# A change to a kernel

A Trainium2 kernel in Tile. Each change is traced through the code before it is run; then its result is given, and at the end why.

## The inputs

From the reference program:

~~~python
D_MODEL = 1024
BATCH = 1
SEQ = 2048
DEPTH = 1
DEC_BATCH = 8
DEC_SEQ = 8
PAST_LEN = 8192
PAGE_SIZE = 128
HEAD_DIM = 64
ATTN_WIDTH = D_MODEL // 2
N_HEADS = ATTN_WIDTH // HEAD_DIM
N_KV_HEADS = N_HEADS // 4
GROUP = N_HEADS // N_KV_HEADS
KV_WIDTH = N_KV_HEADS * HEAD_DIM
WINDOW = 128
BLOCK = WINDOW
POOL_WIDTH = D_MODEL - ATTN_WIDTH
POOL_WINDOWS = (2, 4, 8, 16)
N_POOL_GROUPS = len(POOL_WINDOWS)
POOL_GROUP_WIDTH = POOL_WIDTH // N_POOL_GROUPS
POOL_HIST = max(POOL_WINDOWS) - 1
IN_WIDTH = ATTN_WIDTH + 2 * KV_WIDTH + POOL_WIDTH
N_MEM = 256
N_CROSS_HEADS = 4
CROSS_HEAD_DIM = D_MODEL // N_CROSS_HEADS
D_FF = 4 * D_MODEL
RMS_EPS = 1e-5
NEG_INF = -1e30
kernel_name = 'hymba_swa_sink_pool_memxattn_step'
_drawn_inputs = setup_inputs
def setup_inputs(seed: int = 0) -> dict:
    key = jax.random.key(seed)
    ks = jax.random.split(key, 26)
    f32 = jnp.float32
    def nrm(k, shape, scale=1.0):
        return jax.random.normal(k, shape, f32) * scale
    def gain(k, shape):
        return 1.0 + 0.05 * jax.random.normal(k, shape, f32)
    return {
        'x_prompt': nrm(ks[0], (BATCH, SEQ, D_MODEL)),
        'x_sample': nrm(ks[1], (DEC_BATCH, DEC_SEQ, D_MODEL)),
        'cache_win_k': nrm(ks[2], (DEPTH, DEC_BATCH, WINDOW, N_KV_HEADS, HEAD_DIM)),
        'cache_win_v': nrm(ks[3], (DEPTH, DEC_BATCH, WINDOW, N_KV_HEADS, HEAD_DIM)),
        'state_pool': nrm(ks[4], (DEPTH, DEC_BATCH, POOL_HIST, POOL_WIDTH)),
        'cache_mem_k': nrm(ks[5], (DEPTH, DEC_BATCH, N_MEM, N_CROSS_HEADS, CROSS_HEAD_DIM)),
        'cache_mem_v': nrm(ks[6], (DEPTH, DEC_BATCH, N_MEM, N_CROSS_HEADS, CROSS_HEAD_DIM)),
        'mem_prompt': nrm(ks[7], (BATCH, N_MEM, D_MODEL)),
        'g_mix': gain(ks[8], (DEPTH, D_MODEL)),
        'w_in': nrm(ks[9], (DEPTH, D_MODEL, IN_WIDTH), D_MODEL ** -0.5),
        'attn_sinks': nrm(ks[10], (DEPTH, N_HEADS)),
        'w_pool': nrm(ks[11], (DEPTH, N_POOL_GROUPS, POOL_GROUP_WIDTH, POOL_GROUP_WIDTH), POOL_GROUP_WIDTH ** -0.5),
        'pool_scale': gain(ks[12], (DEPTH, POOL_WIDTH)),
        'w_out': nrm(ks[13], (DEPTH, D_MODEL, D_MODEL), D_MODEL ** -0.5),
        'g_cross': gain(ks[14], (DEPTH, D_MODEL)),
        'g_mem': gain(ks[15], (DEPTH, D_MODEL)),
        'w_cq': nrm(ks[16], (DEPTH, D_MODEL, D_MODEL), D_MODEL ** -0.5),
        'w_ck': nrm(ks[17], (DEPTH, D_MODEL, D_MODEL), D_MODEL ** -0.5),
        'w_cv': nrm(ks[18], (DEPTH, D_MODEL, D_MODEL), D_MODEL ** -0.5),
        'w_co': nrm(ks[19], (DEPTH, D_MODEL, D_MODEL), D_MODEL ** -0.5),
        'g_ffn': gain(ks[20], (DEPTH, D_MODEL)),
        'w_up': nrm(ks[21], (DEPTH, D_MODEL, D_FF), D_MODEL ** -0.5),
        'w_down': nrm(ks[22], (DEPTH, D_FF, D_MODEL), D_FF ** -0.5),
        'g_final': gain(ks[23], (D_MODEL,)),
    }
def setup_inputs(seed=0):
    import zlib
    import numpy as np
    out = dict(_drawn_inputs(seed))
    spreads = {}
    factors = {'g_cross': 8.0}
    for name, (base, spread) in spreads.items():
        noise = np.random.default_rng([zlib.crc32(name.encode()), seed]).standard_normal(out[name].shape)
        drawn = base * np.exp(spread * noise) if base else spread * noise
        out[name] = __import__('jax').numpy.asarray(drawn.astype(out[name].dtype))
    for name, factor in factors.items():
        out[name] = (out[name] * factor).astype(out[name].dtype)
    return out
~~~

## The kernel

This version passes the check below. Parts that the changes do not touch are left out, as marked.

~~~python
from collections import deque
from contextlib import ExitStack
import concourse.bass as bass
import concourse.tile as tile
from concourse import mybir
from concourse.masks import make_identity
from concourse._compat import with_exitstack
F32 = mybir.dt.float32
F32R = mybir.dt.float32r
AF = mybir.ActivationFunctionType
ALU = mybir.AluOpType
P = 128
NB = 384
SEQ = 2048
NTOK = SEQ + 64
EPS = 1e-5
NEG = -1e30
SLOPE = [2.0 ** -(h + 1) for h in range(8)]
POOLW = (2, 4, 8, 16)
SBLOCKS = [
    [(0, 384, 0), (384, 384, 0)],
    [(768, 384, 0), (1152, 384, 0)],
    [(1536, 256, 0), (1792, 256, 64)],
]
V_GMIX, V_GMEM, V_GCROSS, V_GFFN, V_GFINAL = 0, 8, 16, 24, 32
V_PSC, V_SINK, V_SINKS = 40, 44, 52
V_N = 54
C_D, C_DS, C_RC, C_QSC, C_SLS = 0, 256, 640, 704, 708
C_N = 710
ST0 = [0, 768, 1536]
STN = [768, 768, 576]
WIX = {3: 0, 7: 1, 2: 2, 4: 3, 5: 4, 6: 5, 1: 6}
ORD = (2, 4, 5, 3, 1, 7, 6)
ORDU = (2, 4, 5, 1, 3, 7, 6)
MT = 704
MH = 352
NSEG = 3
class Slots:
    def __init__(self, tiles):
        self.free = deque(tiles)
        self.ids = {id(t) for t in tiles}
    def add(self, tiles):
        self.ids |= {id(t) for t in tiles}
        self.free.extend(tiles)
    def take(self, tiles):
        gone = {id(t) for t in tiles}
        left = [t for t in self.free if id(t) not in gone]
        assert len(left) == len(self.free) - len(tiles)
        self.free = deque(left)
    def get(self):
        return self.free.popleft()
    def put(self, *ts):
        for t in ts:
            assert id(t) in self.ids
            self.free.append(t)
@with_exitstack
def kernel_body(ctx: ExitStack, tc: tile.TileContext, io, nW=10, nT=6):
    nc = tc.nc
    pool = ctx.enter_context(tc.tile_pool(name="sb", bufs=1))
    drp = ctx.enter_context(tc.tile_pool(name="dr", bufs=1, space=bass.MemoryType.DRAM))
    def sb(name, cols, dt=F32):
        return pool.tile([P, cols], dt, name=name, tag=name)
    ACTT = [sb(f"act{i}", 4 * NB, F32R) for i in range(16)]
    ACTS = Slots(ACTT)
    WS = Slots([sb(f"w{i}", 1024, F32R) for i in range(nW)])
    FB = [sb(f"fb{i}", 3072) for i in range(2)]
    FH = [[FB[h][:, 1024 * i:1024 * i + 1024] for i in range(3)] for h in range(2)]
    FS = Slots(FH[1] + FH[0])
    CP = [sb(f"cp{i}", 512) for i in range(2)]
    nmc = [0]
    def mc_tile(dt):
        nmc[0] += 1
        return pool.tile([P, 3584], dt, name=f"mc{nmc[0]}", tag="mc")
    ph1 = ctx.enter_context(ExitStack())
    XT = [sb(f"x{i}", 3136) for i in range(2)]
    wo_s = drp.tile([8, P, 1024], F32, name="wo_s", tag="wo_s")
    win_s = drp.tile([10, P, 1024], F32, name="win_s", tag="win_s")
    us_s = drp.tile([8, 7, P, 1024], F32, name="us_s", tag="us_s")
    ds_s = drp.tile([7, 7, P, 1024], F32, name="ds_s", tag="ds_s")
    dn_s = drp.tile([4, P, 1024], F32, name="dn_s", tag="dn_s")
    a_s = drp.tile([2, 4, P, 1024], F32, name="a_s", tag="a_s")
    b_s = drp.tile([8, P, 1024], F32, name="b_s", tag="b_s")
    xq = drp.tile([8, P, NTOK], F32, name="xq", tag="xq")
    hq = drp.tile([8, P, NTOK], F32, name="hq", tag="hq")
# ... lines 85 to 97 left out
    VS = Slots([vt[:, 256 * i:256 * i + 256] for i in range(4)])
    st = Slots([sb(f"st{i}", 20) for i in range(6)])
    psp = ph1.enter_context(tc.tile_pool(name="ps", bufs=1, space=bass.MemoryType.PSUM))
    MM = Slots([psp.tile([P, 512], F32, name=f"mm{i}", tag=f"mm{i}") for i in range(4)])
    AUX = Slots([psp.tile([P, 512], F32, name=f"aux{i}", tag=f"aux{i}") for i in range(4)])
    tsp = ph1.enter_context(tc.tile_pool(name="ts", bufs=1))
    TS = Slots([tsp.tile([P, 400], F32, name=f"t{i}", tag=f"t{i}") for i in range(nT)])
    nc.scalar.preload_act_table_set("natural_log_exp_and_others")
    D_ap = cst[:, C_D:C_D + 256]
    def f32(ap):
        return ap.bitcast(F32)
    def rnd(ps, hi, lo, scale=None):
        if scale is None:
            nc.scalar.copy(hi, ps)
            nc.vector.tensor_tensor(lo, ps, f32(hi), ALU.subtract)
        else:
            nc.scalar.activation(hi, ps, AF.Copy, scale=scale)
            nc.vector.scalar_tensor_tensor(lo, ps, scale, f32(hi), ALU.mult, ALU.subtract)
    def k4(t, n=NB):
        return t[:, 0:4 * NB].rearrange("p (k n) -> p k n", n=NB)[:, :, 0:n]
    def w8(t):
        return t[:].rearrange("p (k c) -> p k c", c=P)
    def mm3(ps, ks, Wh, Wl, Hh, Hl, first=True, final=True):
        last = len(ks) - 1
        for i, k in enumerate(ks):
            nc.tensor.matmul(ps, Wh(k), Hh(k), start=first and i == 0, stop=False)
            nc.tensor.matmul(ps, Wh(k), Hl(k), start=False, stop=False)
            nc.tensor.matmul(ps, Wl(k), Hh(k), start=False, stop=final and i == last)
    class Stream:
        def __init__(self):
            self.items = deque()
            self.ready = deque()
            self.resW = 0
            self.resF = 0
        def add(self, key, *raw, eng=None, ext=False):
            self.items.append((key, raw, eng or nc.vector, ext))
        def emit(self):
# ... lines 135 to 139 left out
            w = 1024 // len(raw)
            for i, src in enumerate(raw):
                nc.sync.dma_start(r[:, w * i:w * i + w], src)
            nc.scalar.copy(th[:], r[:, 0:1024])
            eng.tensor_tensor(tl[:], r[:, 0:1024], f32(th[:]), ALU.subtract)
# ... lines 145 to 147 left out
        def pump(self):
            while self.items and len(WS.free) - 2 >= self.resW and len(self.ready) < 5:
                if self.items[0][3] and len(FS.free) - 1 < self.resF:
                    break
                self.emit()
        def next(self, key):
            if not self.ready:
                self.emit()
            k, th, tl = self.ready.popleft()
            assert k == key, (k, key)
            self.pump()
            return th, tl
    S = Stream()
    CIN = (0, 1, 2, 3, 4, 5, 6, 8, 7, 9)
    FINC, N1W, N1Q = 2, 4, 4
    N1C = ("ck", 4)
    LW = (0, 6, 6)
# ... lines 165 to 187 left out
    for j in range(NSEG):
        for g in range(9):
# ... lines 190 to 192 left out
            if 0 < g < 8:
                for i in ORD:
                    S.add(("ds", j, g - 1, i), ds_s[g - 1, WIX[i]], eng=nc.gpsimd if i in (5, 1) else None)
            if g == 8:
                for c in range(4):
                    S.add(("dn", j, c), dn_s[c])
    class Norm:
        def __init__(self, n, x, on_pe=False):
            self.n, self.x, self.on_pe = n, x, on_pe
            self.acc = None
            self.pm = AUX.get() if on_pe else None
        def sq(self, k, eng=None):
# ... lines 205 to 216 left out
            else:
                t = TS.get()
                nc.scalar.activation(t[:, 0:n], self.x(k), AF.Square)
                nc.gpsimd.tensor_tensor(self.acc[:, 0:n], self.acc[:, 0:n], t[:, 0:n], ALU.add)
                TS.put(t)
        def fin(self):
# ... lines 223 to 237 left out
        def apply(self, g, hi, lo, piece=8):
            n = self.n
            for k in range(8):
                if k and k % piece == 0:
                    yield
                t = TS.get()
                nc.vector.scalar_tensor_tensor(t[:, 0:n], self.x(k), vec[:, g + k:g + k + 1], self.r[:, 0:n], ALU.mult, ALU.mult)
                nc.scalar.copy(hi(k), t[:, 0:n])
                eng = nc.vector if k % 2 == 0 else nc.gpsimd
                eng.tensor_tensor(lo(k), t[:, 0:n], f32(hi(k)), ALU.subtract)
                TS.put(t)
            TS.put(self.r)
    class Act:
        def __init__(self, n):
            self.n = n
            self.h = [ACTS.get(), ACTS.get()]
            self.l = [ACTS.get(), ACTS.get()]
        def hi(self, k, c0=0, c1=None):
            return k4(self.h[k // 4])[:, k % 4, c0:self.n if c1 is None else c1]
        def lo(self, k, c0=0, c1=None):
            return k4(self.l[k // 4])[:, k % 4, c0:self.n if c1 is None else c1]
        def free(self):
            ACTS.put(*self.h, *self.l)
            self.h = self.l = None
    class Blk:
        pass
    def order(nch, head, tail):
        out = []
        for lo_, hi_, outer in ((0, head, True), (head, nch - tail, False), (nch - tail, nch, True)):
            if outer:
                out += [(c, b) for b in (0, 1) for c in range(lo_, hi_)]
            else:
                out += [(c, b) for c in range(lo_, hi_) for b in (0, 1)]
        return out
# ... lines 272 to 300 left out
    RW = 5
    DEF, DEFF = (1, 1), (2, 2)
    PIECE = ((2, 2), (4, 4), (4, 4))
    def flush(all_=False):
        for x in list(later):
            x[0] -= 1
            if all_ or x[0] <= 0:
                later.remove(x)
                g = x[1]()
                if g is None:
                    continue
                if all_:
                    run(g)
                elif next(g, 1) is None:
                    later.append([1, lambda g=g: g])
    def run(g):
        for _ in g:
            pass
    def mix(a, b, ra, rb):
        ea = eb = False
        while not (ea and eb):
            for _ in range(ra):
                if next(a, 1) == 1:
                    ea = True
            for _ in range(rb):
                if next(b, 1) == 1:
                    eb = True
    def put_fold(ps, dsts):
        o = FS.get()
        nc.scalar.copy(o[:, 0:512], ps)
        for dst, src in dsts(o):
            nc.sync.dma_start(dst, src)
        FS.put(o)
    def prep_fold():
        wpr = WS.get()
        nc.sync.dma_start(cst[:], io["cst"])
        wp = FS.get()
        nc.sync.dma_start(wp[:, 0:512], io["wpool"])
        for g in range(4):
            c, sc = slice(P * g, P * g + P), vec[:, V_PSC + g:V_PSC + g + 1]
            nc.scalar.activation(wpr[:, c], wp[:, c], AF.Copy, scale=sc)
            nc.vector.scalar_tensor_tensor(wpr[:, 512 + P * g:640 + P * g], wp[:, c], sc, f32(wpr[:, c]), ALU.mult, ALU.subtract)
        FS.put(wp)
        return wpr
    def fold(g, wpr):
        th, tl = S.next(("wop", g))
        for eh in range(2):
            ps = MM.get()
            mm3(ps[:], [0], lambda k: wpr[:, P * g:P * g + P], lambda k: wpr[:, 512 + P * g:512 + P * g + P],
                lambda k: th[:, 512 * eh:512 * eh + 512], lambda k: tl[:, 512 * eh:512 * eh + 512])
            put_fold(ps[:], lambda o: [(wo_s[4 * eh:4 * eh + 4, :, 512 + P * g:640 + P * g].rearrange("e p c -> p e c"),
                                        o[:, 0:512].rearrange("p (e c) -> p e c", c=P))])
            MM.put(ps)
        WS.put(th, tl)
        if g == 3:
            WS.put(wpr)
    def prologue():
# ... lines 358 to 360 left out
        mem = lambda k: mx[k // 4][:, 256 * (k % 4):256 * (k % 4 + 1)]
        nc.sync.dma_start(vec[:], io["vec"])
        S.emit()
        hm = Act(256)
        nm = Norm(256, mem)
        for i in range(2):
            nc.sync.dma_start(mx[i][:, 0:1024], io["mem"][:, 1024 * i:1024 * (i + 1)])
            for k in range(4 * i, 4 * i + 4):
                g = vec[:, V_GMEM + k:V_GMEM + k + 1]
# ... lines 370 to 374 left out
        S.pump()
        def evac(a, dst, c, ps):
            t = TS.get()
            nc.vector.tensor_tensor(t[:, 0:256], ps[:, 0:256], nm.r[:, 0:256], ALU.mult)
            MM.put(ps)
            nc.sync.dma_start(dst[:, 256 * c:256 * (c + 1)], t[:, 0:256])
            rnd(t[:, 0:256], a.hi(c), a.lo(c))
            TS.put(t)
        pend, outs = [], []
        for name, dst in (("ck", io["mk"]), ("cv", io["mv"])):
            a = Act(256)
            outs.append(a)
            for c in range(8):
# ... lines 388 to 390 left out
                WS.put(th, tl)
                pend.append((a, dst, c, ps))
                if name == "ck" and c == FINC:
                    nm.fin()
# ... lines 395 to 430 left out
    def xrow(s, k, a, z):
        o = k % 4 * STN[s]
        return XT[k // 4][:, o + a:o + z]
    def in_x(s):
        return io["x"][:, 8 * ST0[s]:8 * (ST0[s] + STN[s])].rearrange("p (k t) -> p k t", t=STN[s])
    def make_blks(s):
        blks = []
        off = 0
        for b, (t0, npr, ns) in enumerate(SBLOCKS[s]):
            bl = Blk()
            bl.s, bl.b, bl.t0, bl.np, bl.ns, bl.n, bl.off = s, b, t0, npr, ns, npr + ns, off
            off += npr
            bl.x = (lambda bl: lambda k, c0=0, c1=None: xrow(s, k, bl.off + c0, bl.off + (bl.n if c1 is None else c1)))(bl)
            blks.append(bl)
        return blks
    def norm1_load(bl):
# ... lines 447 to 451 left out
        else:
# ... lines 453 to 455 left out
            for i in range(2):
                nc.sync.dma_start(fb[:, 4 * i * n:4 * (i + 1) * n].rearrange("p (k t) -> p k t", t=n),
                                  in_x(bl.s)[:, 4 * i:4 * i + 4, bl.off:bl.off + n])
            bl.nm = Norm(n, lambda k: fb[:, n * k:n * k + n])
    def norm1_rest(bl):
        bl.h1 = Act(bl.n)
        yield from bl.nm.apply(V_GMIX, bl.h1.hi, bl.h1.lo, PIECE[0][bl.b])
        FS.put(*bl.xs)
    def norm1(bl, wait=2):
        norm1_load(bl)
        for k in range(8):
            bl.nm.sq(k)
        def rest():
            bl.nm.fin()
            yield from norm1_rest(bl)
        later.append([wait, rest])
    def load_x(bl):
        T = STN[bl.s]
        for i in range(2):
            nc.sync.dma_start(XT[i][:, 0:4 * T].rearrange("p (k t) -> p k t", t=T)[:, :, bl.off:bl.off + bl.n],
                              in_x(bl.s)[:, 4 * i:4 * i + 4, bl.off:bl.off + bl.n])
    def superblock(s, blks, nxt):
# ... lines 478 to 482 left out
        for kv in range(2):
            for hl in range(2):
                i = 2 * kv + hl
                if s > 0:
                    nc.gpsimd.tensor_copy(kz[kv][hl][:, 0:P], f32(kcar[:, i * P:i * P + P]))
        v32 = FS.get()
        for bl in blks:
# ... lines 490 to 493 left out
        if last:
# ... lines 495 to 498 left out
            for i in range(2):
                nc.sync.dma_start(cvs[i][:, 0:1024], io["cvz"][:, 1024 * i:1024 * (i + 1)])
            cvz = [c[:, 0:1024].rearrange("p (b v s) -> p b v s", b=4, v=2) for c in cvs]
            smt = TS.get()
            kS = smt[:, 0:128].rearrange("p (v t) -> p v t", t=64)
            vS = smt[:, 128:384].rearrange("p (v t) -> p v t", t=P)
            nc.gpsimd.memset(smt[:, 0:384], 0.0)
            qf = TS.get()
        def in_evac(c, b, ps):
            bl = blks[b]
            n = bl.n
            if c == 0:
                for kv in range(2):
# ... lines 512 to 518 left out
                    if b == 1 and not last:
                        for hl in range(2):
                            i = 2 * kv + hl
                            nc.gpsimd.tensor_copy(kcar[:, i * P:i * P + P], f32(kz[kv][hl][:, P + npt - P:P + npt]))
                if smp is bl:
                    t = TS.get()
                    nc.vector.tensor_copy(t[:, 0:192], ps[:, bl.np - P:n])
                    nc.sync.dma_start(io["wkp"], t[:, 0:P])
                    nc.sync.dma_start(io["wks"][:, :, 120:128], t[:, P:192].rearrange("p (b t) -> p b t", t=8))
                    for kv in range(2):
                        r = slice(64 * kv, 64 * kv + 64)
                        nc.gpsimd.tensor_copy(kS[r, kv, :], t[r, P:192])
                        nc.sync.dma_start(io["wks"][r, :, 0:120], ckz[r, :, kv, 8:P])
                    TS.put(t)
            elif c == 1:
                nc.vector.tensor_copy(v32[:, bl.off:bl.off + n], ps[:, 0:n])
                if smp is bl:
                    nc.sync.dma_start(io["wvp"], v32[:, npt - P:npt])
            elif c < 6:
                j = c - 2
                if last and (c, b) == (2, 0):
                    nc.sync.dma_start(X0[:, 4 * uw:4 * uw + 736].rearrange("p (x t) -> p x t", t=23)[:, :, 0:15], io["spool"].rearrange("p (x t) -> p x t", t=15))
                    nc.sync.dma_start(X1[:, 0:2048], io["ckz"])
                    nc.gpsimd.memset(X1[:, 2048:3136], 0.0)
                for kv in range(2):
                    r = slice(64 * kv, 64 * kv + 64)
# ... lines 545 to 557 left out
            else:
                g = c - 6
                if b == 0:
                    nc.gpsimd.tensor_copy(uext[:, g, 0:15], ucar_v[:, g, :])
                nc.scalar.copy(uext[:, g, 15 + bl.off:15 + bl.off + bl.np], ps[:, 0:bl.np])
                if smp is bl:
                    nc.scalar.copy(us[:, g, :, 15:23], ps[:, bl.np:n].rearrange("p (b t) -> p b t", t=8))
                if b == 1:
                    nc.gpsimd.tensor_copy(ucar_v[:, g, :], uext[:, g, npt:npt + 15])
                    if last and c == CIN[-1]:
                        nc.sync.dma_start(io["poolp"], ucar[:, 0:60])
                pool_mix(g, bl)
        DSC = (1,)
        late = []
        def tick(all_=False):
            for x in list(late):
                x[0] -= 1
                if x[0] <= 0 or all_:
                    late.remove(x)
                    x[1]()
        def pool_mix(g, bl):
# ... lines 579 to 581 left out
            L = n + w - 1
            step = 1
            prev = None
            while step < w:
                t = TS.get()
                L -= step
                nc.gpsimd.tensor_tensor(t[:, 0:L], src[:, step:step + L], src[:, 0:L], ALU.add)
                if prev is not None:
                    TS.put(prev)
# ... lines 591 to 594 left out
        def pool_fin(g, bl, src, prev):
# ... lines 596 to 601 left out
            if bl.t0 == 0:
                rc = cst[:, C_RC + 16 * g:C_RC + 16 * g + 16]
                nc.gpsimd.tensor_tensor(dt[:, 0:16], src[:, 0:16], rc, ALU.mult)
                nc.gpsimd.tensor_tensor(dt[:, 0:16], dt[:, 0:16], ucur[:, 0:16], ALU.subtract)
            TS.put(prev)
            if bl.ns:
                src = us[:, g, :, 16 - w:23]
                L = 8 + w - 1
                step = 1
                prev = None
                while step < w:
                    t = TS.get()
                    L -= step
                    tv = t[:, 0:8 * L].rearrange("p (b t) -> p b t", t=L)
                    nc.gpsimd.tensor_tensor(tv, src[:, :, step:step + L], src[:, :, 0:L], ALU.add)
                    if prev is not None:
                        TS.put(prev)
# ... lines 619 to 626 left out
            if bl.ns and g == CIN[-1] - 6:
                t = FS.get()
                nc.scalar.copy(t[:, 0:480].rearrange("p (x t) -> p x t", t=15), X0[:, 4 * uw:4 * uw + 736].rearrange("p (x t) -> p x t", t=23)[:, :, 8:23])
                nc.sync.dma_start(io["pools"], t[:, 0:480])
                FS.put(t)
        def make_v(so):
            pv = AUX.get()
            nc.tensor.transpose(pv[:, 0:P], v32[:, so:so + P], ident[:])
            v = VS.get()
            src = pv[:, 0:P].rearrange("p (a d) -> p a d", d=64)
            hi = v[:, 0:256].rearrange("p (a x) -> p a x", x=64)[:, 0:4:3, :]
            lo = v[:, 64:192].rearrange("p (a x) -> p a x", x=64)
            rnd(src, hi, lo)
            AUX.put(pv)
            return v
# ... lines 642 to 671 left out
        def attn_exp(u):
            t, k0 = u.st, u.t.k0
            for j in range(4):
                e = u.Lv[:, j, k0:256]
                nc.scalar.activation(e, e, AF.Exp, bias=t[:, 4 + j:5 + j], accum_out=t[:, 8 + j:9 + j])
            nc.scalar.activation(t[:, 12:16], t[:, 12:16], AF.Exp)
        def attn_nrm(u):
            t, k0 = u.st, u.t.k0
            nc.vector.tensor_tensor(t[:, 12:16], t[:, 12:16], t[:, 8:12], ALU.add)
            nc.vector.reciprocal(t[:, 16:20], t[:, 12:16])
            for j in range(4):
                e = u.Lv[:, j, k0:256]
                eng = nc.vector if j in DSC else nc.gpsimd
                eng.tensor_scalar(e, e, t[:, 16 + j:17 + j], 1.0, ALU.mult, ALU.mult)
            st.put(t)
# ... lines 687 to 699 left out
        def attn_pv(u):
# ... lines 701 to 705 left out
            po = MM.get()
            for i, (kb, pt, src) in enumerate(u.pts):
                v = (tl.v if kb == 1 else vprev_)[:, P * kv:P * kv + P]
                nc.tensor.matmul(po[:], v, pt[:, 0:512], start=i == 0, stop=False)
# ... lines 710 to 722 left out
        def attn_sample():
            bl = smp
            LS = FS.get()
# ... lines 726 to 732 left out
            for kv in range(2):
                nc.vector.tensor_copy(vS[0:64, kv, 64 * kv:64 * kv + 64], tv[0:64, 64 * kv:64 * kv + 64])
            nc.sync.dma_start(io["wvs"][:, 120:128, :], tv[0:64, 0:P])
            TS.put(tv)
            for kv in range(2):
                for i in range(2):
                    nc.sync.dma_start(io["wvs"][4 * i:4 * i + 4, 0:120, 64 * kv:64 * kv + 64].rearrange("b s d -> s b d"), cvz[i][8:P, :, kv, 64 * kv:64 * kv + 64])
            Lv = LS[:, 0:768].rearrange("p (i s) -> p i s", s=192)
            for kv in range(2):
# ... lines 742 to 758 left out
            for i in range(4):
                nc.gpsimd.tensor_scalar(Lv[:, i, :], Lv[:, i, :], t[:, 32 + i:33 + i], 1.0, ALU.mult, ALU.mult)
            TS.put(qf)
            yield
# ... lines 763 to 807 left out
        def evac_in(c, b, ps):
            in_evac(CIN[c], b, ps)
            qdone.add((c, b))
            if s:
                work.step()
# ... lines 813 to 850 left out
        LAGS, ORDER, RA, RB = (0, 0, 1, 2, 3), (0, 1, -1, 2, 3, -1, 4, -1), 1, 1
# ... lines 852 to 866 left out
        def add_evac(c, b, ps):
            bl = blks[b]
            nc.vector.tensor_tensor(bl.x(c), ps[:, 0:bl.n], bl.x(c), ALU.add)
            bl.norm.sq(c)
            work.step()
        def mix_hi(hl):
            return lambda b, k: k4(blks[b].q[hl] if k < 4 else blks[b].d[hl], blks[b].n)[:, k % 4, :]
        def after_out(b):
            bl = blks[b]
            bl.norm.fin()
            ACTS.put(*bl.q, *bl.d)
            bl.h2 = Act(bl.n)
            yield from bl.norm.apply(V_GCROSS, bl.h2.hi, bl.h2.lo, 8 if last and b else PIECE[1][b])
# ... lines 880 to 887 left out
        PTZ = [mt[:, 1088 * i:1088 * i + 1088] for i in range(2)]
        def cross():
            pend = None
            def cross_b(u):
                bl, c0, hf, Pt = u
                ps = AUX.get()
                for i in range(4):
                    nc.tensor.transpose(ps[:, P * i:P * i + P], Pt[:, P * i:P * i + P], ident[:])
                FS_or.put(Pt)
                d = slice(c0, c0 + P)
                rnd(ps[:].rearrange("p (i n) -> p i n", n=P), k4(bl.pt[hf][0])[:, :, d], k4(bl.pt[hf][1])[:, :, d])
                AUX.put(ps)
            FS_or = cp
            sqs = []
            for hf in range(2):
# ... lines 903 to 905 left out
                A = [S.next(("A", s, hf, kp)) for kp in range(4)]
                for bl in blks:
                    bl.pt[hf] = [ACTS.get(), ACTS.get()]
                    for c0 in range(0, bl.np, P):
# ... lines 910 to 920 left out
                        for h in range(2):
                            nc.gpsimd.tensor_scalar(Pt[:, 256 * h:256 * h + 256], Pt[:, 256 * h:256 * h + 256], t[:, 6 + h:7 + h], 1.0, ALU.mult, ALU.mult)
                        MM.put(ps)
                        st.put(t)
# ... lines 925 to 943 left out
        def load_split(src):
            r, th, tl = FS.get(), ACTS.get(), ACTS.get()
            nc.sync.dma_start(r[:, 0:1024], src)
            nc.scalar.copy(th[:, 0:1024], r[:, 0:1024])
            nc.vector.tensor_tensor(tl[:, 0:1024], r[:, 0:1024], f32(th[:, 0:1024]), ALU.subtract)
            FS.put(r)
            return th, tl
        def sample_cross():
# ... lines 952 to 970 left out
            for bg in range(2):
                nc.gpsimd.memset(qzc[bg][:, 0:1024], 0.0)
                qv = qzc[bg][:, 0:1024].rearrange("p (i x) -> p i x", x=P)
                for b in range(4):
# ... lines 975 to 978 left out
            for bg in range(2):
                qv = qzc[bg][:, 0:1024].rearrange("p (i x) -> p i x", x=P)
                for b in range(4):
                    for hh in range(2):
                        kk = FS.get()
                        nc.sync.dma_start(kk[:, 0:1024], io["cmk"][4 * bg + b, hh])
                        for i in range(4 * hh, 4 * hh + 4):
                            h, db = i // 2, i % 2
# ... lines 987 to 1001 left out
            for g in range(2):
                nc.gpsimd.tensor_scalar(pp[:, 256 * g:256 * g + 256], pp[:, 256 * g:256 * g + 256], t[:, 6 + g:7 + g], 1.0, ALU.mult, ALU.mult)
            st.put(t)
            ptz = PTZ
            for bg in range(2):
                nc.gpsimd.memset(ptz[bg][:, 0:1088], 0.0)
                for mb in range(2):
                    ps = AUX.get()
# ... lines 1010 to 1018 left out
            for bg in range(2):
                for b in range(4):
                    for mb in range(2):
                        vv = FS.get()
                        nc.sync.dma_start(vv[:, 0:1024], io["cmv"][4 * bg + b, mb])
                        for h in range(4):
                            nc.tensor.matmul(o2[32 * h:32 * h + 32, 256 * bg:256 * bg + 256],
# ... lines 1026 to 1075 left out
        def add_evac2(c, b, ps):
            bl = blks[b]
            nc.vector.tensor_tensor(bl.x(c, 0, bl.np), ps[:, 0:bl.np], bl.x(c, 0, bl.np), ALU.add)
            bl.norm.sq(c)
            if nxt is not None:
                work.nb += 1
                if work.nb == 10:
                    work.recall()
                work.step()
# ... lines 1085 to 1093 left out
        T = STN[s]
        def keep(dst, bl):
            for i in range(2):
                tc.keep_in_program_order(nc.sync.dma_start(
                    dst[4 * i:4 * i + 4, :, bl.t0:bl.t0 + bl.n].rearrange("k p t -> p k t"),
                                  XT[i][:, 0:4 * T].rearrange("p (k t) -> p k t", t=T)[:, :, bl.off:bl.off + bl.n]))
        def after_co(b):
# ... lines 1101 to 1115 left out
            def nxt_rest():
                for bl in nxt:
                    bl.nm.fin()
                    yield
                for bl in nxt:
                    yield from norm1_rest(bl)
            later.append([1, nxt_rest])
        else:
# ... lines 1124 to 1126 left out
            A = fb[:, 0:1408]
            def first():
                yield from xprep(0, A, fb[:, 1408:2816])
                while len(ACTS.free) < 2:
                    yield
                xlast(A)
# ... lines 1133 to 1143 left out
    Xc, Xn = {}, {}
    def xload(j, h, m, dst):
        c = MT * j + MH * h
        nc.sync.dma_start(dst[:, 0:4 * MH].rearrange("p (k t) -> p k t", t=MH),
                          hq[4 * m:4 * m + 4, :, c:c + MH].rearrange("k p t -> p k t"))
    def xprep(j, A, B):
        def room(n=2):
            while len(ACTS.free) < n:
                yield
        def split(i, src):
            hi, lo = ACTS.get(), ACTS.get()
            for q in range(2):
                c = slice(2 * MH * q, 2 * MH * q + 2 * MH)
                nc.scalar.copy(hi[:, c], src[:, c])
                nc.vector.tensor_tensor(lo[:, c], src[:, c], f32(hi[:, c]), ALU.subtract)
            Xn[i] = (hi, lo)
        def comb(dst, other, op):
            for q in range(2):
                c = slice(2 * MH * q, 2 * MH * q + 2 * MH)
                nc.vector.tensor_tensor(dst[:, c], dst[:, c], other[:, c], op)
        X11, X21, X22, X12 = (0, 0), (0, 1), (1, 1), (1, 0)
        xload(j, *X11, A)
# ... lines 1166 to 1200 left out
    def xlast(A):
        hi, lo = ACTS.get(), ACTS.get()
        for q in range(2):
            c = slice(2 * MH * q, 2 * MH * q + 2 * MH)
            nc.scalar.copy(hi[:, c], A[:, c])
            nc.vector.tensor_tensor(lo[:, c], A[:, c], f32(hi[:, c]), ALU.subtract)
        Xn[6] = (hi, lo)
    def mlp(mt):
        T, nh = MT, MH
        FS.take(FH[0])
        MC = [mt[:, 4 * nh * i:4 * nh * i + 4 * nh] for i in range(2)]
        ph1.close()
        psm = ctx.enter_context(tc.tile_pool(name="pm", bufs=1, space=bass.MemoryType.PSUM))
        DD = Slots([psm.tile([P, 1024], F32, name=f"d{i}", tag=f"d{i}") for i in range(4)])
        tsm = ctx.enter_context(tc.tile_pool(name="tm", bufs=1))
        XB = tsm.tile([P, 4 * nh], F32, name="xb", tag="xb")
        td = tsm.tile([P, 2 * nh], F32, name="td", tag="td")
        TD = Slots([td, mt[:, 8 * nh:10 * nh], pool.tile([P, 2 * nh], F32, name="td2", tag="vt")])
        NS = Slots(CP + [pool.tile([P, 512], F32, name="ns2", tag="kcar")])
        actn = {id(t): i for i, t in enumerate(ACTT)}
        nret = [0]
        def v2(d):
            return d[:].rearrange("p (q c) -> p q c", q=2)[:, :, 0:nh]
        def w2(t):
            return t[:, 0:2 * nh].rearrange("p (q c) -> p q c", c=nh)
        def Rv(g, b, m):
            return FB[g % 2][:, 4 * b * nh:4 * (b + 1) * nh].rearrange("p (q m c) -> p q m c", m=2, c=nh)[:, :, m, :]
        def R(g, b, k, w=1):
            return FB[g % 2][:, (4 * b + k) * nh:(4 * b + k + w) * nh]
        def xr4(j):
            return XT[j][:, 0:4 * T].rearrange("p (a m t) -> p a m t", a=2, m=2)
        def role(m, h, j):
            return xr4(j)[:, :, m, h * nh:h * nh + nh]
        def mac(i, j):
            return MC[i - 4][:, 2 * j * nh:2 * (j + 1) * nh].rearrange("p (a t) -> p a t", t=nh)
        def loadx(j, h):
            c = MT * j + nh * h
            for i in range(2):
                nc.sync.dma_start(XT[i][:, 0:4 * T].rearrange("p (k t) -> p k t", t=T)[:, :, h * nh:h * nh + nh],
                                  xq[4 * i:4 * i + 4, :, c:c + nh].rearrange("k p t -> p k t"))
        def adjust():
            merge(6, 2, ALU.add, nc.gpsimd)
            merge(6, 3, ALU.add, nc.gpsimd)
        def relu2(v):
            nc.scalar.activation(v, v, AF.Relu)
            nc.scalar.activation(v, v, AF.Square)
        def ups(j, g):
            c11, c12, c21, c22 = Rv(g, 0, 0), Rv(g, 1, 0), Rv(g, 0, 1), Rv(g, 1, 1)
            sm = {}
            for i in ORDU:
# ... lines 1251 to 1286 left out
                if j == 0 and i in (4, 1, 7):
                    work.step()
        def hsplit(g, i, dst):
            X11, X21, X12, X22 = R(g, 0, 0, 2), R(g, 0, 2, 2), R(g, 1, 0, 2), R(g, 1, 2, 2)
            pre = {4: (X21, X11, ALU.subtract), 3: (X12, X22, ALU.subtract), 1: (X11, X22, ALU.add),
                   7: (X21, X11, ALU.add), 6: (X12, X11, ALU.add)}.get(i)
            if pre:
                nc.gpsimd.tensor_tensor(pre[0], pre[0], pre[1], pre[2])
            src = {2: X11, 5: X22, 4: X21, 3: X12, 1: X11, 7: X21, 6: X12}[i]
            hi, lo = dst[:, 0:2 * nh], dst[:, 2 * nh:4 * nh]
            nc.scalar.copy(hi, src)
            nc.vector.tensor_tensor(lo, src, f32(hi), ALU.subtract)
            return hi, lo
        def downs(j, g):
            hc = {}
            def make(x):
                if x < 7:
                    hc[x] = hsplit(g, ORD[x], HC[x % 2])
            make(0)
            make(1)
            for x, i in enumerate(ORD):
                th, tl = S.next(("ds", j, g, i))
                Hh, Hl = hc[x]
# ... lines 1310 to 1333 left out
        M = {7: (0, 0), 3: (0, 1), 2: (1, 0), 6: (1, 1)}
        def merge(dst, src, op, eng, xs=(0, 1)):
            for x in xs:
                o = mac(src, x) if src in (4, 5) else role(*M[src], x)
                v = role(*M[dst], x)
                eng.tensor_tensor(v, v, o, op)
        def mend(b, mp):
            if mp % 2 == 0:
                x = (mp // 2,)
                for d, o, op in (((6, 2, ALU.subtract), (2, 4, ALU.add), (7, 4, ALU.subtract), (7, 5, ALU.subtract)),
                                 ((6, 3, ALU.subtract), (3, 5, ALU.add)))[b]:
                    merge(d, o, op, nc.vector, x)
        def half(h):
            f = Blk()
            f.h, f.acc = h, None
            return f
        def fin_sq(f, mp, pe):
# ... lines 1351 to 1361 left out
            else:
                nc.gpsimd.tensor_tensor(f.acc[:, 0:2 * nh], f.acc[:, 0:2 * nh], t[:, 0:2 * nh], ALU.add)
                TD.put(t)
        def final(j, f, pe):
# ... lines 1366 to 1382 left out
            for k in range(8):
                v = xrow_m(k, f.h)
                nc.vector.scalar_tensor_tensor(v, v, vec[:, V_GFINAL + k:V_GFINAL + k + 1], y[:, 0:nh], ALU.mult, ALU.mult)
                if k % 2 == 1:
                    src = XT[k // 4][:, (k - 1) % 4 * T:((k - 1) % 4 + 2) * T].rearrange("p (k t) -> p k t", t=T)
                    nc.sync.dma_start(yv[:, k - 1:k + 1, f.h * nh:f.h * nh + nh], src[:, :, f.h * nh:f.h * nh + nh])
                    if k < 7:
                        yield
# ... lines 1391 to 1397 left out
        def xrow_m(k, h):
            o = k % 4 * T + h * nh
            return XT[k // 4][:, o:o + nh]
        def down_last(j):
            pe = j == NSEG - 1
            nret[0] += 1
            hf = pool.tile([P, 3072], F32R, name=f"hf{nret[0]}", tag="fb0")
# ... lines 1405 to 1431 left out
                    left[mp] -= 1
                    if left[mp] == 0:
                        WS.put(th, tl)
                    flush()
                later.append([2, lambda b=b: final(j, fs[b], pe and b == 1)])
            nret[0] += 1
            FB[0] = pool.tile([P, 3072], F32, name=f"fr{nret[0]}", tag="fb0")
            keepers.append(FB[0])
        keepers = []
        def borrow():
            t = ACTS.get()
            i = actn[id(t)]
            nret[0] += 1
            f = pool.tile([P, 4 * NB], F32, name=f"af{nret[0]}", tag=f"act{i}")
            keepers.extend((t, f))
            return i, f
        def give(i):
            nret[0] += 1
            t = pool.tile([P, 4 * NB], F32R, name=f"ar{nret[0]}", tag=f"act{i}")
            keepers.append(t)
            actn[id(t)] = i
            ACTS.add([t])
        S.resF = 0
        S.resW = 0
        for h in range(2):
            loadx(0, h)
        adjust()
        for j in range(NSEG):
            HC = [ACTS.get(), ACTS.get()]
            ups(j, 0)
            for g in range(1, 7):
                ups(j, g)
                downs(j, g - 1)
            nx = j + 1 < NSEG
            if nx:
                def gen(j=j):
                    while not ACTS.free:
                        yield
                    i0, f0 = borrow()
                    for _ in xprep(j + 1, XB, f0[:, 0:4 * nh]):
                        yield
                        yield
                    give(i0)
                later.append([1, gen])
            ups(j, 7)
            downs(j, 6)
            down_last(j)
            if nx:
                n = 0
                while len(Xn) < 6:
                    flush()
                    n += 1
                    assert n < 100
                ACTS.put(*HC)
                while len(ACTS.free) < 4:
                    flush()
                xlast(XB)
                Xc.update(Xn)
                Xn.clear()
    class Work:
        def __init__(self):
            src = {"u": (us_s, io["wup"]), "d": (ds_s, io["wdn"])}
            grp = [(k, g) for g in range(8) for k in "ud"][:-1]
            self.units, self.made = [], set()
            self.diffs = [(us_s if k == "u" else ds_s, io["wup"] if k == "u" else io["wdn"], g) for k, g in grp]
            one = [("c", win_s[2 * g:2 * g + 2], io["win"][2 * g:2 * g + 2], None) for g in range(5)]
            one += [("c", wo_s[4 * h:4 * h + 4, :, 0:512], io["woa"][4 * h:4 * h + 4], None) for h in range(2)]
            prev = []
            for k, g in grp:
                o, w = src[k]
                cp_ = [("c", o[g, i], w[g, b], None) for i, b in enumerate((0, 1, 2, 3, 0, 2))]
                ac = [("a", o[g, i], w[g, b], (k, g) if i == 5 else None) for i, b in ((1, 3), (2, 3), (4, 1), (5, 0))]
                while cp_ or prev:
                    if cp_:
                        self.units.append(cp_.pop(0))
                    if prev:
                        self.units.append(prev.pop(0))
                    elif one:
                        self.units.append(one.pop(0))
                prev = ac
            self.units += [("c", dn_s[h:h + 1], io["wdl"][h:h + 1], None) for h in range(4)]
            self.units += prev
            self.n = 0
            self.tile = None
            self.job = None
            self.more = True
        def ready(self, k, g):
            return (k, g) in self.made and all(not (d[2] == g and d[0] is (us_s if k == "u" else ds_s)) for d in self.diffs)
        def step(self):
            self.n += 1
            if self.job:
                (o, w, g), at = self.job
                t = self.tile
                if self.n - at == DLAG:
                    tc.keep_in_program_order(nc.vector.tensor_tensor(t[:, 0:1024], t[:, 0:1024], t[:, 1024:2048], ALU.subtract))
                elif self.n - at == DLAG + 2:
                    tc.keep_in_program_order(nc.sync.dma_start(o[g, 6], t[:, 0:1024]))
                    self.job = None
                    if not self.more:
                        self.tile = None
            elif self.tile is not None and self.diffs:
                x = self.diffs.pop(0)
                o, w, g = x
                for i in range(2):
                    tc.keep_in_program_order(nc.sync.dma_start(self.tile[:, 1024 * i:1024 * i + 1024], w[g, 3 * i]))
                self.job = (x, self.n)
                return
            if self.units:
                kind, dst, src, done = self.units.pop(0)
                if kind == "c":
                    tc.keep_in_program_order(nc.gpsimd.dma_start(dst, src))
                else:
                    tc.keep_in_program_order(nc.gpsimd.dma_start(dst, src, accum_op=ALU.add, max_dma_last_dim=2048))
                if done:
                    self.made.add(done)
        def lend(self, t):
            self.tile = t
            self.more = True
        def recall(self):
            self.more = False
            if not self.job:
                self.tile = None
    DLAG = 3
    work = Work()
    vcarry = [None]
    blk = [make_blks(s) for s in range(3)]
    prologue()
    for s in range(3):
        mt = superblock(s, blk[s], blk[s + 1] if s < 2 else None)
    mlp(mt)
    flush(True)
_OUTS = [
    ("y", (P, 8 * NTOK)), ("wkp", (P, P)), ("wvp", (P, P)), ("poolp", (P, 60)), ("mk", (P, 2048)), ("mv", (P, 2048)),
    ("wks", (P, 8, P)), ("wvs", (8, P, P)), ("pools", (P, 480)),
]
def _layout(inp):
    import numpy as np
    A = {k: np.asarray(v) for k, v in inp.items()}
    def cols(w):
        k = w.shape[0] // P
        return np.ascontiguousarray(w.reshape(k, P, -1, P).transpose(2, 1, 0, 3).reshape(-1, P, k * P))
    def rows(w):
        return np.ascontiguousarray(w.reshape(-1, P, w.shape[1]))
    arr = {}
    xt = np.concatenate([A["x_prompt"][0], A["x_sample"].reshape(64, 1024)], 0)
    parts = []
    for t0, n in zip(ST0, STN):
        parts.append(xt[t0:t0 + n].T.reshape(8, P, -1).transpose(1, 0, 2).reshape(P, -1))
    arr["x"] = np.ascontiguousarray(np.concatenate(parts, 1))
    arr["mem"] = np.ascontiguousarray(A["mem_prompt"][0].T.reshape(8, P, 256).transpose(1, 0, 2).reshape(P, -1))
    hp = [h for j in range(4) for h in (j, 4 + j)]
    perm = np.concatenate([np.arange(64 * h, 64 * h + 64) for h in hp])
    order = np.concatenate([np.arange(512, 768), perm, np.arange(768, 1280)])
    arr["win"] = cols(A["w_in"][0][:, order])
    wo = A["w_out"][0]
    arr["woa"] = cols(wo[perm])
    arr["wop"] = rows(wo[512:])
    arr["wpool"] = np.ascontiguousarray(A["w_pool"][0].transpose(2, 0, 1).reshape(P, 512))
    arr["wck"] = cols(A["w_ck"][0])
    arr["wcv"] = cols(A["w_cv"][0])
    arr["wcqt"] = cols(np.ascontiguousarray(A["w_cq"][0].T))
    arr["wcq"] = rows(A["w_cq"][0])
    arr["wco"] = rows(A["w_co"][0])
    wu = cols(A["w_up"][0]).reshape(8, 2, 2, P, 2, 2, 256).transpose(0, 1, 5, 3, 2, 4, 6)
    arr["wup"] = np.ascontiguousarray(wu.reshape(8, 4, P, 4, 256).transpose(0, 3, 2, 1, 4).reshape(8, 4, P, 1024))
    wd = A["w_down"][0].reshape(8, 4, P, 4, 2, P).transpose(0, 3, 2, 4, 1, 5)
    wd = wd.reshape(8, 4, P, 1024)
    arr["wdl"] = np.ascontiguousarray(wd[7])
    arr["wdn"] = np.ascontiguousarray(wd[0:7].reshape(7, 4, P, 4, 256).transpose(0, 3, 2, 1, 4).reshape(7, 4, P, 1024))
    ck = A["cache_win_k"][0]
    cv = A["cache_win_v"][0]
    ckz = np.zeros((P, 8, 2, P), np.float32)
    cvz = np.zeros((P, 8, 2, P), np.float32)
    for kv in range(2):
        ckz[64 * kv:64 * kv + 64, :, kv, :] = ck[:, :, kv, :].transpose(2, 0, 1)
        cvz[:, :, kv, 64 * kv:64 * kv + 64] = cv[:, :, kv, :].transpose(1, 0, 2)
    arr["ckz"] = ckz.reshape(P, 2048)
    arr["cvz"] = cvz.reshape(P, 2048)
    sp = A["state_pool"][0]
    arr["spool"] = np.ascontiguousarray(sp.reshape(8, 15, 4, P).transpose(3, 2, 0, 1).reshape(P, 480))
    cmk = A["cache_mem_k"][0].reshape(8, 256, 8, P)
    arr["cmk"] = np.ascontiguousarray(cmk.transpose(0, 2, 3, 1).reshape(8, 2, 4, P, 256).transpose(0, 1, 3, 2, 4).reshape(8, 2, P, 1024))
    arr["cmv"] = np.ascontiguousarray(A["cache_mem_v"][0].reshape(8, 2, P, 1024))
# ... lines 1615 to 1630 left out
    for g in range(2):
# ... lines 1632 to 1638 left out
        pass
    for g, w in enumerate(POOLW):
        cst[:, C_RC + 16 * g:C_RC + 16 * g + 16] = 1.0 / np.minimum(np.arange(16) + 1, w)
    for j in range(4):
# ... lines 1643 to 1648 left out
def kernel(**inputs):
# ... lines 1650 to 1655 left out
    for name, a in arr.items():
        feed[f"in_{name}"] = a
        io[name] = nc.dram_tensor(f"in_{name}", a.shape, F32, kind="ExternalInput").ap()
    for name, shape in _OUTS:
        io[name] = nc.dram_tensor(f"out_{name}", shape, F32, kind="ExternalOutput").ap()
# ... lines 1661 to 1680 left out
~~~

## The check

Each version is built for the chip and then run in the instruction-level simulator with its race detector on. The run must end, and the outputs must be finite and agree with the reference within bounds. A version can fail by a data race, a semaphore race, a deadlock, NaN or inf, wrong values, a read of memory that it has not written, or a refusal by the build. The simulator fills memory that was never written with NaN and refuses most reads of bytes that still belong to an earlier tile. Tile gives a tile its slot at its first write; tiles of one tag take their slots in the order in which the code first writes them, while other ready work may be reordered; a deadlock over slots is found when the kernel is built.

## Change 1, to the kernel above

~~~diff
--- before.py
+++ after.py
@@ -1499,7 +1499,7 @@
             prev = []
             for k, g in grp:
                 o, w = src[k]
-                cp_ = [("c", o[g, i], w[g, b], None) for i, b in enumerate((0, 1, 2, 3, 0, 2))]
+                cp_ = [("c", o[g, 0:4], w[g], None), ("c", o[g, 4:6], w[g, 0:4:2], None)]
                 ac = [("a", o[g, i], w[g, b], (k, g) if i == 5 else None) for i, b in ((1, 3), (2, 3), (4, 1), (5, 0))]
                 while cp_ or prev:
                     if cp_:
~~~

### Trace

1. The only hunk, in `Work.__init__`, replaces six "c" units per group with two: `("c", o[g, 0:4], w[g], None)` and `("c", o[g, 4:6], w[g, 0:4:2], None)`. It touches the DRAM tiles `us_s` and `ds_s`, the inputs `io["wup"]` and `io["wdn"]`, and the length of `cp_`, which drives the interleaving loop. No SBUF, PSUM or pool tag is named.

2. Shapes and mapping. `us_s` is `[8, 7, P, 1024]`, so `o[g, 0:4]` is [4, 128, 1024]; `w[g]` of `wup`, laid out as `(8, 4, P, 1024)`, is also [4, 128, 1024]. `o[g, 4:6]` is [2, 128, 1024], and `w[g, 0:4:2]` picks blocks 0 and 2, also two. The old pairs were i = 0..5 with b = 0, 1, 2, 3, 0, 2, so every slot receives the same block. `ds_s` has seven groups and `wdn` is `(7, 4, P, 1024)`; `grp` drops the last "d" entry, so g stays at most 6 there. The data of the copies is right.

3. Engine legality. `step` issues the "c" kind with `nc.gpsimd.dma_start(dst, src)`, DRAM to DRAM, with no cast. Rows of 1024 contiguous fp32 remain contiguous. The Trainium skill's DMA page says that two DMAs on one queue are unordered and need the completion semaphore. The accumulating "a" units write `o[g, 1]`, `o[g, 2]`, `o[g, 4]`, `o[g, 5]`, which overlap the wider copies. Are they still ordered? Both ends are slices of one Tile DRAM tile, and Tile tracks the write-after-write overlap, so the accumulate waits for the copy. Copies of a group are also appended before its `ac`, which runs as `prev` in the following group. That closes.

4. The interleaving loop, first trip: k = "u", g = 0, `prev = []`, `cp_` of length 2. Iteration one appends a copy; `prev` is empty, so `elif one:` pops `win_s[0:2]`. Iteration two appends the second copy and pops `win_s[2:4]`. Both lists are empty and the loop ends. Then `prev = ac`, four units.

5. Second trip: k = "d", g = 0, two copies, four in `prev`. Iteration one: copy, `prev.pop(0)`. Iteration two: copy, `prev.pop(0)`. Iterations three and four: only `prev.pop(0)`. The `elif one` arm is reached only when `prev` is empty inside an iteration, which needs more copies than accumulates. With 2 against 4 this never occurs.

6. A middle trip and the last, ("u", 7), behave like step 5: four `prev`, two copies, no visit to `one`. In total two `one` units are issued out of seven (five `win_s` pairs and two `wo_s` halves).

7. Was this closed in the old code? The first group had six copies with an empty `prev`, taking six of seven; the second had six copies against four accumulates, leaving two visits, which took the seventh. So all seven were queued early. After the loop only `self.units += [("c", dn_s[h:h + 1], ...)]` and `self.units += prev` follow. `one` is a local list, so the remaining five are dropped, whatever number of `step` calls is made.

8. What is left unwritten: `win_s[4:10]` and `wo_s[:, :, 0:512]`. Other writers printed: `put_fold` through `fold` writes `wo_s[4 * eh:4 * eh + 4, :, 512 + P * g:640 + P * g]`, only columns 512 and up. No printed line other than `Work` writes `win_s`.

9. Are they read? The stream entries for the input and output projections lie in left-out lines 165 to 192, so the exact reads are not visible. Both tiles are scratch with no other printed purpose than weight staging, as `ds_s` and `dn_s` are read by `S.add`. The reads would go through `nc.sync.dma_start(r[:, w * i:w * i + w], src)` in `emit`, taking bytes no instruction wrote; these are then split into `th` and `tl` and fed to matmuls.

10. Remaining place: `made.add(done)` hangs on the "a" unit with i == 5, still appended for each group, and `diffs` is unchanged, so `ready` is not starved. Fewer units only finish sooner.

11. Weighing: the copies themselves are sound, but shortening `cp_` starves `one` on every schedule. The forecast is a read of never-written DRAM scratch, met as soon as a later superblock streams `win_s` or the upper half of the `wo_s` rows; NaN flowing from that fill is the next most likely label.

Verdict before the run: it reads memory that it has not written, or goes out of bounds (chance of passing: 4 in 100).

### Result

The version produced NaN or inf.

~~~text
NonfiniteError: win_s_93 has 131072 nan elements, 100%
~~~

## Trying a fix

Steps 6 to 8 of the trace found this fault: five entries of `one` are dropped. The message's `win_s_93` is the tile `win_s`, and 131072 = 128 x 1024 is one whole block of it, 100% NaN. The repair must queue all seven entries early, `wo_s` included.

~~~diff
--- before.py
+++ after.py
@@ -1502,5 +1502,5 @@
                 cp_ = [("c", o[g, 0:4], w[g], None), ("c", o[g, 4:6], w[g, 0:4:2], None)]
                 ac = [("a", o[g, i], w[g, b], (k, g) if i == 5 else None) for i, b in ((1, 3), (2, 3), (4, 1), (5, 0))]
-                while cp_ or prev:
+                while cp_ or prev or one:
                     if cp_:
                         self.units.append(cp_.pop(0))
~~~

The first trip now queues two copies and all seven `one` entries, nine units in all, so each entry sits no later than in the passing kernel, where the seventh was unit 22. Later trips only alternate copies and accumulates, and every copy still precedes its group's accumulates. The remaining risk is a left-out line that relies on unit timing, or trouble with the wide copies that the NaN hid; both look small. Chance of passing: 88 in 100.

The patched version passed the check.

The run confirms that the patched version passes, with wide copies and all seven `one` entries queued; it was not run on a chip. The patch cures the fault at the loop condition and gives up no part of the change. "Later trips only alternate" is false: with two copies against four accumulates, a trip queues a copy, an accumulate, a copy and then three accumulates in a row. No other list needs mending: `self.units += prev` drains the last accumulates.

## Why change 1 failed

The deciding rule comes from the code: `while cp_ or prev:` may end with `one` still filled, and nothing after the loop drains that local list. Before the change only the copy count protected it: six copies against an empty `prev`, then six against four accumulates. The stream entries that read `win_s` stand in left-out lines. A chip would be harmed too: by the printed code nothing writes those weights, so the projections would likely use leftover DRAM contents.

The trace in hindsight. The cause was reached; the result came as NaN, which step 11 ranked second behind a read of never-written memory. Steps 5 to 7 decided it, and the recount agrees.

One step is false. Step 11 speaks of "the upper half of the `wo_s` rows"; the missing columns are `0:512`, the lower half, as step 8 had it, while `put_fold` writes from 512 up.

Step 9 rested on left-out stream entries for the reads; the result settles that a `win_s` block is read unwritten. The missing `wo_s` half was not reported. The patched version queues all seven units, so it does not have that gap.

To carry over. When a change shortens a list that paces an interleaving loop, count how often each arm runs, and check that every side list the loop drains is empty at its end or drained afterwards.
